# A change to a kernel

A Trainium2 kernel in raw Bass. Each change is traced through the code before it is run; then its result is given, and at the end why.

## The inputs

From the reference program:

~~~python
D_MODEL = 1024
BATCH = 1
SEQ = 256
DEPTH = 1
DEC_BATCH = 1
DEC_SEQ = 64
PAST_LEN = 512
CHUNK = 64
N_META = 16
H_R = 8
HEAD_R = 64
D_R = H_R * HEAD_R
LORA_W = 64
LORA_A = 64
LORA_G = 128
RWKV_IN = 3 * D_R + LORA_W + LORA_A + LORA_G
RWKV_SPLITS = (D_R, 2 * D_R, 3 * D_R, 3 * D_R + LORA_W, 3 * D_R + LORA_W + LORA_A)
LNX_EPS = 64e-5
H_F = 8
HEAD_F = 64
D_F = H_F * HEAD_F
FOX_IN = 3 * D_F + H_F
Q_BLOCK = 128
D_IN = RWKV_IN + FOX_IN
D_MIX = D_R + D_F
N_KEYS = 128
N_EXPERTS = N_KEYS * N_KEYS
PEER_HEADS = 8
PEER_TOPK = 16
D_KEY = 256
D_KEY_HALF = D_KEY // 2
PEER_BLOCK = 256
ALPHA = (2.0 * DEPTH) ** 0.25
BETA = (8.0 * DEPTH) ** -0.25
LN_EPS = 1e-5
kernel_name = 'rwkv7_fox_peer_streaming_step'
~~~

The reference program's inputs, by name, type and shape:

~~~text
x_prompt: float32 [1, 256, 1024]
x_sample: float32 [1, 64, 1024]
state_rwkv_shift: float32 [1, 1, 1, 1792]
state_rwkv_wkv: float32 [1, 1, 8, 64, 64]
cache_fox_k: float32 [1, 1, 512, 8, 64]
cache_fox_v: float32 [1, 1, 512, 8, 64]
cache_fox_logf: float32 [1, 1, 512, 8]
meta_tokens: float32 [16, 1024]
ln_in_g: float32 [1024]
ln_in_b: float32 [1024]
w_in: float32 [1, 1024, 3336]
rwkv_mix: float32 [1, 1792]
rwkv_w0: float32 [1, 512]
rwkv_w2: float32 [1, 64, 512]
rwkv_a0: float32 [1, 512]
rwkv_a2: float32 [1, 64, 512]
rwkv_g2: float32 [1, 128, 512]
rwkv_k_k: float32 [1, 512]
rwkv_k_a: float32 [1, 512]
rwkv_r_k: float32 [1, 8, 64]
rwkv_lnx_g: float32 [1, 512]
rwkv_lnx_b: float32 [1, 512]
fox_b_f: float32 [1, 8]
fox_norm_g: float32 [1, 512]
w_out: float32 [1, 1024, 1024]
ln1_g: float32 [1, 1024]
ln1_b: float32 [1, 1024]
peer_w_q: float32 [1, 1024, 2048]
peer_keys1: float32 [1, 128, 128]
peer_keys2: float32 [1, 128, 128]
peer_u: float32 [1, 16384, 1024]
peer_v: float32 [1, 16384, 1024]
ln2_g: float32 [1, 1024]
ln2_b: float32 [1, 1024]
~~~

## The kernel

This version passes the check below. Parts that the changes do not touch are left out, as marked.

~~~python
from contextlib import ExitStack
import numpy as np
import concourse.bass as bass
from concourse import mybir
ALU = mybir.AluOpType
ACT = mybir.ActivationFunctionType
AX_X = mybir.AxisListType.X
F32 = mybir.dt.float32
F32R = mybir.dt.float32r
U32 = mybir.dt.uint32
P = 128
D = 1024
KT = D // P
N_META, SEQ, DEC, PAST = 16, 256, 64, 512
TP = N_META + SEQ
T = TP + DEC
H, HD = 8, 64
NJ = H * HD // P
RW_TILES = 14
CH = 64
PADP = -(-TP // CH) * CH
TC = PADP + DEC
NG = TC // P
QB = 104
# ... lines 25 to 31 stand in the diff
XQ = 4
PH = 8
ALPHA = 2.0 ** 0.25
LN_EPS = 1e-5
LNX_EPS = 64e-5
# ... lines 37 to 40 left out
GIT = 12
NGR = T // 4
OH_SLOTS, GRID_BANKS = 4, 6
# ... lines 44 to 55 left out
I_K = V_ITEMS
I_Q = I_K + K_ITEMS
# ... lines 58 to 64 left out
UNITS = (PROMPT_UNITS[:12] + [("s", 0, 0), ("s", 1, 0)] + PROMPT_UNITS[12:18] + [("s", 2, 0), ("s", 3, 0)]
# ... lines 66 to 68 left out
def taken(f):
    act = FILL[f][0] in "GVF"
    return act, sum((x[0] in "GVF") == act for x in FILL[:f + 1])
# ... lines 72 to 86 left out
def unit_shape(u):
# ... lines 88 to 90 left out
    rows = min(QB, TP - QB * b)
    tiles = [(QB * i, min(QB, TP - QB * i)) for i in range(b + 1)]
    return rows, sum(n for _, n in tiles), tiles
def build(nc, xT, cols, wbig, wf, w2a2, g2, keysT, ckT, cv, clf, s0T, uT, vE,
          yT, wkvo, ko, vpo, vso, lfo, sho):
    ctx = ExitStack()
    with ctx:
# ... lines 98 to 105 left out
            def put(self, name, shape, dt=F32):
                n = int(np.prod(shape[1:])) * 4
                n = -(-n // 32) * 32
                t = at(name, shape, self.pos, dt)
                self.pos += n
                assert self.pos <= self.end, (name, self.pos - self.end)
                return t
# ... lines 113 to 153 left out
        pos = routing.put("pos", [P, 16], U32)
# ... lines 155 to 169 left out
        ones2 = last.put("ones2", [P, P])
        XF = last.put("XF", [P, KT, T])
        SQF = last.put("SQF", [P, KT, T])
        SDF = last.put("SDF", [P, T])
        m = Region(BASE, TAIL)
# ... lines 175 to 182 stand in the diff
        ones8_at = m.pos
        ones8 = m.put("ones8", [H, KEYS])
        w2s_at = m.pos
        w2s = m.put("w2s", [P, NJ * P])
        g2s = m.put("g2s", [P, NJ * P])
        wfl = at("wfl", [P, KT * H], m.pos, F32R)
# ... lines 189 to 197 left out
        DL = m.put("DL", [P, NJ, TC // CH])
        att_at = m.pos
# ... lines 200 to 206 left out
        pr = m.put("pr", [P, 2, KEYS])
        pt = m.put("pt", [P, 2, 5 * P])
        st = m.put("st", [P, 2, 4])
        att_end = m.pos
# ... lines 211 to 222 stand in the diff
        kN = g.put("kN", [P, H, HD])
# ... lines 224 to 229 stand in the diff
        o = Region(att_at + 2 * PH * T * 4, att_end)
        X1 = o.put("X1", [P, KT, T])
        SQ1 = o.put("SQ1", [P, KT, T])
        assert o.pos <= g.pos - 2 * KT * T * 4
        wring_at = m.pos
# ... lines 235 to 238 left out
        Zs = at("Zs", [P, 2, NJ, HD], m.pos)
        pb = m.put("pb", [P, 3, TC + 1])
        BH = [m.put("BH0", [P, TC]), m.put("BH1", [P, TC]), at("BH2", [P, TC], w2s_at), at("BH3", [P, TC], ones8_at)]
# ... lines 242 to 248 left out
        AR = r2.put("AR", [P, 2, NJ, TC])
        LS = r2.put("LS", [P, NJ, TC])
        PS = ctx.enter_context(nc.psum_tensor("PS", [P, 8, 512], F32))
# ... lines 252 to 267 left out
        s_fill, s_fill_act, s_fill_dve = (sem(x) for x in ("s_fill", "s_fill_act", "s_fill_dve"))
        s_nat, s_natev, s_A, s_Aev, s_tt, s_tn, s_tnev, s_nm, s_lx, s_xs, s_ly, s_up = (
            sem(x) for x in ("s_nat", "s_natev", "s_A", "s_Aev", "s_tt", "s_tn", "s_tnev", "s_nm", "s_lx", "s_xs",
                             "s_ly", "s_up"))
        s_akv, s_akvev, s_w1, s_w1ev, s_y1, s_y1ev, s_z, s_zev, s_ya, s_yaev, s_ms, s_stt, s_y, s_yev = (
            sem(x) for x in ("s_akv", "s_akvev", "s_w1", "s_w1ev", "s_y1", "s_y1ev", "s_z", "s_zev", "s_ya", "s_yaev",
                             "s_ms", "s_stt", "s_y", "s_yev"))
# ... lines 275 to 289 left out
        def col(name, k=0, n=1, rows=P):
            c = COLS[name] + k
            return colv[0:rows, c:c + n]
        def over(ap2, n):
            return ap2.unsqueeze(1).to_broadcast([ap2.shape[0], n, ap2.shape[1]])
# ... lines 295 to 298 left out
        def head(h):
            return h // 2, HD * (h % 2)
        def scaled(k, n, c):
            return c if isinstance(k, int) else k * n + c
# ... lines 303 to 308 stand in the diff
            sp.dma_start(colv[:], cols).then_inc(s_cols, 16)
            for q in range(XQ):
                ks = slice(KT // XQ * q, KT // XQ * (q + 1))
                sp.dma_start(xin[:, ks, :], xT[:, ks, :]).then_inc(s_x[q], 16)
# ... lines 313 to 344 left out
            for i in range(I_WO, N_ITEMS):
                load(i)
                if i == I_WO + RAWS - 1:
                    sp.wait_ge(s_stt, 6)
# ... lines 349 to 370 left out
        def _(pool):
            n = [0]
            def own(ins):
                n[0] += 1
                ins.then_inc(s_pool, 1)
                pool.wait_ge(s_pool, n[0])
            def select(t, pattern, op, base, cm, fill):
                own(nc.gpsimd.affine_select(out=t, in_=t, pattern=pattern, compare_op=op, fill=fill, base=base,
                                            channel_multiplier=cm))
            nc.gpsimd.memset(ones[:], 1.0 / D).then_inc(s_onesg, 1)
            own(nc.gpsimd.memset(ident[:], 0.0))
            select(ident[:], [[-1, P]], ALU.not_equal, 0, 1, 1.0)
            own(nc.gpsimd.memset(blk[:], 0.0))
# ... lines 384 to 401 stand in the diff
            own(nc.gpsimd.memset(amask[:], 0.0))
            select(amask[:], [[-1, P]], ALU.is_ge, 0, 1, NEG)
            own(nc.gpsimd.memset(keep[:], 1.0))
            own(nc.gpsimd.memset(keep[:, 0:TC:CH], 0.0))
            own(nc.gpsimd.memset(ones8[:], 1.0))
            own(nc.gpsimd.memset(qx[HD:KX, :, :], 0.0))
            select(qx[HD:KX, :, :], [[-1, H], [0, T]], ALU.not_equal, 0, 1, 1.0)
# ... lines 409 to 414 left out
            for dst, src in ((kx[HD:KX, :, 0:TP], lf[:, 3, 0:TP]), (kx[HD:KX, :, TP:T], lfs[:, 1, PAST:KEYS]),
                             (ckx[HD:KX, :, :], lfs[:, 1, 0:PAST])):
                nc.gpsimd.tensor_scalar(dst, over(src, H), -1.0, 0.0, ALU.mult, ALU.add).then_inc(s_negc, 1)
# ... lines 418 to 432 left out
            for gi in range(NG):
                for l in range(1, 6):
                    for hf in range(2):
                        if l == 1:
# ... lines 437 to 443 stand in the diff
            wlo_of(I_WO + 1)
            def lo(c, q):
                pool.wait_ge(s_hhi2, c + 1)
                cols_ = slice(256 * (q % 2), 256 * (q % 2) + 256)
# ... lines 448 to 453 left out
            select(identb[:], [[-1, P]], ALU.not_equal, 0, 1, 1.0)
            own(nc.gpsimd.iota(iotak[:], pattern=[[1, NK]], base=0, channel_multiplier=0,
                               allow_small_or_imprecise_dtypes=True))
            own(nc.gpsimd.iota(iota16[:], pattern=[[0, 16], [1, 16]], base=0, channel_multiplier=0,
# ... lines 458 to 465 left out
            k = slice(0, KT // 2)
            nc.gpsimd.tensor_tensor(H1s[:, k, :], H1h[:, k, :].bitcast(F32), H1l[:, k, :].bitcast(F32),
                                    ALU.add).then_inc(s_h1s, 1)
            def grids(k, q):
                g_ = q if by_dve(q) else q - 3
                if by_dve(q):
                    pool.wait_ge(s_oh, scaled(k, GIT, q + 1))
                    tok = bass.ds(scaled(k, 4 * GIT, 4 * q), 4)
                    nc.gpsimd.tensor_tensor(oh[q % OH_SLOTS][:, 1, :, :], oh[q % OH_SLOTS][:, 1, :, :], along(pairg[:, tok], NK),
                                            ALU.mult).then_inc(s_ohb_pool, 1)
                elif g_ >= 0 or not isinstance(k, int):
                    weigh(scaled(k, per(g_), before(g_) + 1), before(g_) % 2, scaled(k, 4 * GIT, 4 * g_))
            def weigh(n, slot, t0):
                pool.wait_ge(s_gev, n)
                w = W[:, :, bass.ds(t0, 4)].rearrange("p e t -> p t e")
                nc.gpsimd.tensor_tensor(w, gridv[:, slot, :].rearrange("p (t e) -> p t e", e=NI), w,
                                        ALU.mult).then_inc(s_w_pool, 1)
# ... lines 483 to 494 left out
        def _(act):
            n = [0]
            def own(ins):
                n[0] += 1
                ins.then_inc(s_act, 1)
                act.wait_ge(s_act, n[0])
            def A(out, in_, f, **kw):
                return nc.scalar.activation(out, in_, f, **kw)
# ... lines 503 to 509 left out
            def whi_of(i):
# ... lines 511 to 513 left out
                A(whi[i % HIS][:], raw[i % RAWS][:], ACT.Copy).then_inc(s_whi, 1)
            def evacuate(i):
                if i < V_ITEMS:
                    if i == V_ITEMS - 1:
                        act.wait_ge(s_item, V_ITEMS)
                        for b in range(NQB):
                            A(vp[0:QB, b, :], PS[0:QB, 4 + b, :], ACT.Copy).then_inc(s_vev, 1)
                        A(vs[HD:P, 4, :], PS[HD:P, 3 + NQB, :], ACT.Copy).then_inc(s_vev, 1)
# ... lines 522 to 524 left out
                if i < I_RW:
                    dst, j, scale = (kx, i - I_K, 1.0) if i < I_Q else (qx, i - I_Q, HD ** -0.5)
                    A(dst[0:HD, 2 * j, :], b[0:HD, 0:T], ACT.Copy, scale=scale)
                    A(dst[0:HD, 2 * j + 1, :], b[HD:P, 0:T], ACT.Copy, scale=scale).then_inc(s_pev, 1)
# ... lines 529 to 536 left out
                A(s[:, PADP + 1:TC + 1], b[:, TP:T], ACT.Copy).then_inc(s_pev, 1)
            def attention(s):
                if s < NU:
                    rows, keys, _ = unit_shape(UNITS[s])
# ... lines 541 to 544 left out
                    A(pr[0:rows, s % 2, 0:keys], flat(PS, 512 * b, keys)[0:rows], ACT.Exp,
                      bias=st[0:rows, s % 2, 1:2], accum_out=st[0:rows, s % 2, 2:3]).then_inc(s_exp, 1)
                if 1 <= s <= NU:
                    u = s - 1
                    rows, _, tiles = unit_shape(UNITS[u])
# ... lines 550 to 562 left out
                if s >= 2:
# ... lines 564 to 566 left out
                    if kind == "s":
                        A(oT[:, a, TP:T], PS[:, 6 + u % 2, 0:DEC], ACT.Copy).then_inc(s_oev, 1)
                    else:
                        rows = unit_shape(UNITS[u])[0]
                        j, o_ = head(a)
                        A(oT[o_:o_ + HD, j, QB * qb:QB * qb + rows], PS[o_:o_ + HD, 6 + u % 2, 0:rows],
                          ACT.Copy).then_inc(s_oev, 1)
# ... lines 574 to 577 left out
            A(wfh[:], wfs[:], ACT.Copy).then_inc(s_wfh, 1)
            for j in range(KT):
                act.wait_ge(s_ln, j + 1)
                A(hTh[:, j, :], hT[:, j, :], ACT.Copy).then_inc(s_hhi, 1)
# ... lines 582 to 588 left out
            def channels(r):
# ... lines 590 to 592 left out
                if r == 2:
                    act.wait_ge(s_xm, 2)
                    A(xm[:, 13, :], xm[:, 13, :], ACT.Sigmoid).then_inc(s_tanh, 1)
                    for j in range(NJ):
                        act.wait_ge(s_lora, 2 * j + 1)
                        A(AR[:, 0, j, :], PS[:, 6, 0:TC], ACT.Sigmoid, bias=col("w0", j)).then_inc(s_loev, 1)
                        act.wait_ge(s_lora, 2 * j + 2)
                        A(AA[:, j, :], PS[:, 7, 0:TC], ACT.Sigmoid, bias=col("a0", j)).then_inc(s_loev, 1)
                if 3 <= r < 3 + NJ:
# ... lines 602 to 605 left out
                    A(BH[j][:], xm[:, NJ + j, :], ACT.Square, scale=col("k_k", j)).then_inc(s_kksq, 1)
                if r == 4:
                    act.wait_ge(s_ls, 1)
                    A(AR[:, 1, :, :], LS[:], ACT.Exp, scale=CDEC).then_inc(s_d, 1)
                if r == 5:
                    act.wait_ge(s_lprev, 1)
                    A(AR[:, 0, :, :], AR[:, 0, :, :], ACT.Exp, scale=CDEC).then_inc(s_dprev, 1)
                if r == 6:
                    A(LS[:], LS[:], ACT.Exp, scale=-CDEC).then_inc(s_dprev, 1)
                if r == 8:
                    act.wait_ge(s_rn, NJ)
                    for j in range(NJ):
                        A(BH[j][:], BH[j][:], ACT.Sqrt).then_inc(s_kkrt, 1)
# ... lines 619 to 629 left out
            def fill(f):
                kind, x = kind_of(f - 1)
                if kind == "M":
                    act.wait_ge(s_fill_dve, taken(f - 1)[1])
                    A(GSQ[:], AR[:, 0, :, P * x:P * x + P], ACT.Square).then_inc(s_gsq, 1)
                if kind == "F":
                    act.wait_ge(s_fn, x + 1)
                    A(MXh[:, x, :], oT[:, x, :], ACT.Copy).then_inc(s_mxh, 1)
                kind, x = kind_of(f - 2)
                if kind == "V":
                    act.wait_ge(s_gy, x + 1)
                    A(MXh[:, NJ:KT, P * x:P * x + P], AR[:, 0, :, P * x:P * x + P], ACT.Copy).then_inc(s_mxh, 1)
# ... lines 642 to 645 left out
                if kind == "G":
                    A(xm[:, NJ + x, :], b[:, 0:TC], ACT.Copy).then_inc(s_fill_act, 1)
                if kind == "V":
                    A(GSD[:].rearrange("p j t -> p (j t)"), b, ACT.Sqrt, bias=LNX_EPS).then_inc(s_fill_act, 1)
                if kind == "F":
                    A(FSQ[:, x, :], b[:, 0:T], ACT.Sqrt, bias=1e-6).then_inc(s_fill_act, 1)
            act.wait_ge(s_oev, NU)
            act.wait_ge(s_out, 16 * (NQB + 4))
            for gi in range(NG):
                for k, dst in enumerate((vN, bN, kN, AX)):
                    act.wait_ge(s_nat, 4 * gi + k + 1)
                    if k == 0 and gi:
                        act.wait_ge(s_ya, gi)
                    src = PS[:, 6 + k % 2, :].rearrange("p (h c) -> p h c", c=HD)
# ... lines 660 to 667 stand in the diff
                if gi == 0:
                    A(FSQ[:], oT[:], ACT.Square).then_inc(s_osq, 1)
                for l in range(1, 6):
                    for hf in range(2):
# ... lines 672 to 686 stand in the diff
            act.wait_ge(s_gc, 1)
            A(GSQ[:], AR[:, 0, :, P * (NG - 1):TC], ACT.Square).then_inc(s_gsq, 1)
            act.wait_ge(s_fill, len(FILL) + 2)
            A(GSD[:].rearrange("p j t -> p (j t)"), PS[:, 7, :], ACT.Sqrt, bias=LNX_EPS).then_inc(s_fill_act, 1)
            act.wait_ge(s_gy, NG)
            for a, z, w in chunk_tokens(NG - 1):
                ins = A(MXh[:, NJ:KT, z:z + w], AR[:, 0, :, a:a + w], ACT.Copy)
# ... lines 694 to 699 left out
            for j in range(KT):
                act.wait_ge(s_ln, KT + j + 1)
                A(H1h[:, j, :], X1[:, j, :], ACT.Copy).then_inc(s_h1h, 1)
            def quarter(c, q, load):
# ... lines 704 to 707 left out
                A(hhiq[q % 4][:], hraw[q // 2 % 4][:, 256 * (q % 2):256 * (q % 2) + 256], ACT.Copy).then_inc(s_hhi2, 1)
            for i in range(I_WQ, N_ITEMS):
                if i > I_WQ:
# ... lines 711 to 713 left out
                    A(QT[:, q, :], PS[:, (i - 1) % 2, 0:T], ACT.Copy).then_inc(s_qev, 1)
            act.wait_ge(s_item, N_ITEMS)
            A(QT[:, 2 * PH - 1, :], PS[:, (N_ITEMS - 1) % 2, 0:T], ACT.Copy).then_inc(s_qev, 1)
            for c in range(4):
                quarter(c, c, 16)
            for k in range(12):
                act.wait_ge(s_scp, k + 1)
                A(scores[:, 512 * k:512 * k + 512], PS[:, 2 + k % 2, :], ACT.Copy).then_inc(s_scev, 1)
# ... lines 722 to 747 left out
            def gates(k, q):
                act.wait_ge(s_oh, scaled(k, GIT, q + 1))
                for x in range(4):
                    o_ = oh[q % OH_SLOTS][:, 1, x, :]
# ... lines 752 to 754 left out
            def fetch(k, g_):
# ... lines 756 to 758 left out
                A(gridv[:, before(g_) % 2, :], PS[:, 2 + g_ % GRID_BANKS, :], ACT.Copy).then_inc(s_gev, 1)
# ... lines 760 to 772 left out
            def down(e, s, load):
                if not isinstance(e, int) or e >= 2:
                    act.wait_ge(s_down, e * 2 - 2)
                A(Wh[s][:], W[:, bass.ds(e, 1), :].rearrange("p a t -> p (a t)"), ACT.Copy).then_inc(s_wh, 1)
                for b in range(2):
# ... lines 778 to 780 left out
                    A(hhv[2 * s + b][:], hraw[2 * s + b][:], ACT.Copy).then_inc(s_vhi, 1)
# ... lines 782 to 793 left out
        def _(pe):
            mm = nc.tensor.matmul
# ... lines 796 to 839 left out
            def scores_of(s):
                kind, a, qb = UNITS[s]
                rows, keys, tiles = unit_shape(UNITS[s])
# ... lines 843 to 852 left out
                for e in range(2):
                    h, o_ = 2 * a + e, HD * e
# ... lines 855 to 858 left out
            def transposes_of(u):
                kind = UNITS[u][0]
                rows, _, tiles = unit_shape(UNITS[u])
# ... lines 862 to 871 left out
            def values_of(u):
                kind, a, qb = UNITS[u]
                rows, _, tiles = unit_shape(UNITS[u])
# ... lines 875 to 881 left out
                for e in range(2 if kind == "s" else 1):
                    h = 2 * a + e if kind == "s" else a
                    o_ = head(h)[1]
# ... lines 885 to 924 left out
            def within(r):
                if 4 <= r < 4 + NJ:
# ... lines 927 to 929 left out
                    mm(PS[:, 7, 0:TC], blk[:], BH[j][:], start=True, stop=True).then_inc(s_n2, 1)
# ... lines 931 to 950 left out
            def fill(f):
                if f >= 2:
                    by_act, n = taken(f - 2)
                    pe.wait_ge(s_fill_act if by_act else s_fill_dve, n)
                kind, x = kind_of(f)
                b = PS[:, 6 + f % 2, :]
                if kind == "G":
                    pe.wait_ge(s_tanh, 2)
                    ins = mm(b[:, 0:TC], g2s[:, P * x:P * x + P], xm[:, 13, :], start=True, stop=True)
                if kind == "B":
                    ins = mm(b, blk[:], xm[:, 0:NJ, :].rearrange("p j t -> p (j t)")[:, 512 * x:512 * x + 512], start=True,
                             stop=True)
                if kind == "M":
                    pe.wait_ge(s_yev, 2 * x + 2)
                    ins = mm(b.rearrange("p (j t) -> p j t", j=NJ), blk[:], AR[:, 0, :, P * x:P * x + P], start=True, stop=True)
                if kind == "V":
                    pe.wait_ge(s_gsq, x + 1)
                    ins = mm(b, blk[:], GSQ[:].rearrange("p j t -> p (j t)"), start=True, stop=True)
                if kind == "F":
                    pe.wait_ge(s_osq, 1)
                    ins = mm(b[:, 0:T], blk[:], FSQ[:, x, :], start=True, stop=True)
                ins.then_inc(s_fill, 1)
            pe.wait_ge(s_oev, NU)
            for gi in range(NG):
                tok = slice(P * gi, P * gi + P)
# ... lines 976 to 1017 stand in the diff
                    for hf in range(2):
                        n = 10 * gi + 2 * (l - 1) + hf
                        pe.wait_ge(s_nm, n + 1)
                        if l == 1:
# ... lines 1022 to 1075 stand in the diff
                    cc = 2 * gi + c
                    s_in = cc if cc < 5 else 6
                    if c:
                        pe.wait_ge(s_stt, cc)
                    for h in range(H):
                        j, o_ = head(h)
# ... lines 1082 to 1087 stand in the diff
                                 Y1[o_:o_ + HD, j, CH * c:CH * c + CH], start=True, stop=True)
                    ins.then_inc(s_y, 1)
            FOX, RWKV = range(0, NJ), range(NJ, KT)
            pe.wait_ge(s_stt, 2 * NG)
            pe.wait_ge(s_yev, 2 * NG)
            mm(PS[:, 6, :].rearrange("p (j t) -> p j t", j=NJ), blk[:], AR[:, 0, :, P * (NG - 1):TC], start=True,
# ... lines 1094 to 1097 left out
            mm(PS[:, 7, :], blk[:], GSQ[:].rearrange("p j t -> p (j t)"), start=True, stop=True).then_inc(s_fill, 1)
# ... lines 1099 to 1107 left out
            mm(PS[:, MEAN_BANK, 0:T], ones[:], SD[:], start=True, stop=True).then_inc(s_mean, 1)
# ... lines 1109 to 1114 left out
            for tt, t0 in enumerate((0, P, T - P)):
                for k4 in range(4):
# ... lines 1117 to 1119 left out
                    for x in range(4):
                        q = 4 * k4 + x
                        ins = mm(PS[:, 2 + k % 2, P * x:P * x + P], QT[:, q, t0:t0 + P], kst[:, q % 2, :], start=True, stop=True)
# ... lines 1123 to 1189 left out
        def _(dve):
            v = nc.vector
            n = [0]
            def own(ins):
                n[0] += 1
                ins.then_inc(s_dve, 1)
                dve.wait_ge(s_dve, n[0])
            def tt(out, a, b, op):
                return v.tensor_tensor(out, a, b, op)
# ... lines 1199 to 1202 left out
            def norm_apply(n, X, out, sd, g_, b_, lo=None):
# ... lines 1204 to 1206 left out
                for j in range(KT + 3 if lo else KT + 1):
# ... lines 1208 to 1213 left out
                    if lo and j >= 3:
                        dst, hi, hi_done, done = lo
# ... lines 1216 to 1234 left out
            def maxima(u):
                rows, keys, _ = unit_shape(UNITS[u])
# ... lines 1237 to 1239 left out
            def probabilities(u):
                rows, keys, _ = unit_shape(UNITS[u])
# ... lines 1242 to 1246 left out
            def channels(h):
# ... lines 1248 to 1296 left out
                if h == 24:
                    tt(LS[:], k_, LS[:], ALU.mult).then_inc(s_prep, 1)
            for i in range(I_WO):
                if 2 <= i < I_RW:
                    wlo_of(i + 1)
                if i == V_ITEMS - 1:
# ... lines 1303 to 1307 left out
                    v.tensor_tensor_scan(lfs[:, 1, :], ones8[:], lfs[:, 0, :], 0.0, ALU.mult, ALU.add).then_inc(s_logf, 1)
# ... lines 1309 to 1343 left out
            def trailing(x):
                for a, z, w in chunk_tokens(x):
                    ins = tt(MXl[:, NJ:KT, z:z + w], AR[:, 0, :, a:a + w], MXh[:, NJ:KT, z:z + w].bitcast(F32), ALU.subtract)
                ins.then_inc(s_mxl, 1)
            def fill(f):
# ... lines 1349 to 1352 left out
                if kind == "B":
                    c = slice(512 * x, 512 * x + 512)
                    v.scalar_tensor_tensor(AA[:].rearrange("p j t -> p (j t)")[:, c], b, float(HD),
                                           v_.rearrange("p j t -> p (j t)")[:, c], ALU.mult, ALU.mult).then_inc(s_fill_dve, 1)
                if kind == "M":
                    y = AR[:, 0, :, P * x:P * x + P]
                    tt(y, y, b.rearrange("p (j t) -> p j t", j=NJ), ALU.subtract).then_inc(s_fill_dve, 1)
                if kind == "V":
                    dve.wait_ge(s_fill_act, taken(f)[1])
                    own(head_norm(x, False))
                if kind == "F":
                    dve.wait_ge(s_fill_act, taken(f)[1])
                    own(v.reciprocal(FSQ[:, x, :], FSQ[:, x, :]))
                    own(tt(oT[:, x, :], oT[:, x, :], FSQ[:, x, :], ALU.mult))
                    v.tensor_scalar(oT[:, x, :], oT[:, x, :], col("fnorm", x), None, ALU.mult).then_inc(s_fn, 1)
                kind, x = kind_of(f - 1)
                if kind == "V":
                    dve.wait_ge(s_fill_dve, taken(FILL.index("B2"))[1])
# ... lines 1371 to 1374 left out
                    tt(MXl[:, x, :], oT[:, x, :], MXh[:, x, :].bitcast(F32), ALU.subtract).then_inc(s_mxl, 1)
                kind, x = kind_of(f - 2)
                if kind == "V":
                    dve.wait_ge(s_gy, x + 1)
# ... lines 1379 to 1423 stand in the diff
                dve.wait_ge(s_yaev, gi + 1)
                for c in range(2):
                    cc = 2 * gi + c
                    s_to = cc + 1 if cc < 5 else 7
                    dve.wait_ge(s_ms, cc + 1)
                    own(tt(states[:, s_to, :, :], PS[:, c, 0:NJ * HD].rearrange("p (j v) -> p j v", j=NJ),
                           along(DL[:, :, cc], HD), ALU.mult))
                    tt(states[:, s_to, :, :], states[:, s_to, :, :], Zs[:, c, :, :], ALU.add).then_inc(s_stt, 1)
                    dve.wait_ge(s_y, cc + 1)
                    y = AR[:, 0, :, CH * cc:CH * cc + CH]
                    tt(y, y, PS[:, 2 + c, 0:NJ * CH].rearrange("p (j t) -> p j t", j=NJ), ALU.add).then_inc(s_yev, 1)
            dve.wait_ge(s_yev, 2 * NG)
            fill(len(FILL))
            dve.wait_ge(s_fill, len(FILL) + 1)
            y = AR[:, 0, :, P * (NG - 1):TC]
            tt(y, y, PS[:, 6, :].rearrange("p (j t) -> p j t", j=NJ), ALU.subtract).then_inc(s_gc, 1)
            dve.wait_ge(s_gc, 1)
            dve.wait_ge(s_fill_act, taken(len(FILL) - 1)[1] + 1)
# ... lines 1442 to 1446 left out
            for i in range(I_WO, I_WQ):
# ... lines 1448 to 1450 left out
                v.scalar_tensor_tensor(X1[:, i - I_WO, :], hT[:, i - I_WO, :], ALPHA, PS[:, i % 2, 0:T], ALU.mult,
                                       ALU.add).then_inc(s_wo, 1)
                k = i - I_WO
                if k:
# ... lines 1455 to 1457 left out
                    tt(SD[:], X1[:, 0, :] if k == 1 else SD[:], X1[:, k, :], ALU.add).then_inc(s_sum, 1)
# ... lines 1459 to 1515 left out
            tt(best[:], best[:], along(gsum[:], 16), ALU.mult).then_inc(s_routed, 1)
            for x, dst in enumerate((pair1, pair2, pairg)):
                dve.wait_ge(s_pt, x + 1)
                v.tensor_copy(dst[:, 0:2 * P], PS[:, 4 + x, 0:2 * P]).then_inc(s_pairs, 1)
                v.tensor_copy(dst[:, 2 * P:T], PS[:, 4 + x, 2 * P + 3 * P - T:3 * P]).then_inc(s_pairs, 1)
            def one_hots(k, q):
                if q >= OH_SLOTS or not isinstance(k, int):
                    dve.wait_ge(s_grid, scaled(k, GIT, q - (OH_SLOTS - 1)))
                tok = bass.ds(scaled(k, 4 * GIT, 4 * q), 4)
                tt(oh[q % OH_SLOTS][:], iotak[:].unsqueeze(1).unsqueeze(1).to_broadcast([P, 2, 4, NK]),
                   pair12[:, :, tok].unsqueeze(3).to_broadcast([P, 2, 4, NK]), ALU.is_equal).then_inc(s_oh, 1)
            def weigh(k, g_):
                dve.wait_ge(s_grid, scaled(k, GIT, g_ + 1))
                w = W[:, :, bass.ds(scaled(k, 4 * GIT, 4 * g_), 4)].rearrange("p e t -> p t e")
                tt(w, PS[:, 2 + g_ % GRID_BANKS, :].rearrange("p (t e) -> p t e", e=NI), w, ALU.mult).then_inc(s_w_dve, 1)
# ... lines 1531 to 1592 left out
    ins = {
        "xT": x.reshape(T, KT, P).transpose(2, 1, 0),
        "cols": cols,
        "wbig": np.stack(items),
        "wf": w_in[:, RW + 3 * DR:].reshape(KT, P, H).transpose(1, 0, 2).reshape(P, KT * H),
        "w2a2": np.concatenate([a["rwkv_w2"][0], a["rwkv_a2"][0]]),
# ... lines 1599 to 1630 left out
~~~

## The check

Each version is built for the chip and then run in the instruction-level simulator with its race detector on. The run must end, and the outputs must be finite and agree with the reference within bounds. A version can fail by a data race, a semaphore race, a deadlock, NaN or inf, wrong values, a read of memory that it has not written, or a refusal by the build. The simulator fills memory that was never written with NaN and refuses most reads of bytes that still belong to an earlier tile.

## Change 1, to the kernel above

~~~diff
--- before.py
+++ after.py
@@ -25,7 +25,6 @@
 NQB = -(-TP // QB)
 KEYS = PAST + DEC
 MEAN_BANK, VAR_BANK = 2, 3
-A_BANKS = ((0, 2), (4, 0))
 NORM_ORDER = [list(range(KT)), list(range(KT)), [2, 3, 0, 1, 4, 5, 6, 7]]
 KX = HD + H
 NK = 128
@@ -175,8 +174,8 @@
         ident = m.put("ident", [P, P])
         ones = m.put("ones", [P, P])
         blk = m.put("blk", [P, P])
-        causal = m.put("causal", [P, 2 * P])
-        lev = m.put("lev", [P, 6, P])
+        causal = m.put("causal", [P, 2 * CH])
+        lev = m.put("lev", [P, 6, CH])
         eye2 = m.put("eye2", [P, HD])
         amask = m.put("amask", [P, P])
         keep = m.put("keep", [P, TC])
@@ -211,12 +210,12 @@
         xin = at("xin", [P, KT, T], att_at + 24576)
         SQ0 = at("SQ0", [P, KT, T], att_at + 24576 + KT * T * 4)
         g = Region(att_at, att_end)
-        NR = g.put("NR", [P, H, 2 * P])
-        AK = g.put("AK", [P, H, 2 * P])
-        Tn = g.put("Tn", [P, H, P])
-        TT = g.put("TT", [P, H, P])
-        Xs = g.put("Xs", [P, H, P])
-        Nm = g.put("Nm", [P, 2, H // 2, P])
+        NR = g.put("NR", [P, 2, NJ, 2, CH])
+        AK = g.put("AK", [P, 2, NJ, 2, CH])
+        Tn = g.put("Tn", [P, 2, NJ, CH])
+        TT = g.put("TT", [P, 2, NJ, CH])
+        Xs = g.put("Xs", [P, 2, NJ, CH])
+        Nm = g.put("Nm", [P, 2, NJ, CH])
         AX = g.put("AX", [P, H, P])
         X12 = g.put("X12", [P, H, P])
         bN = g.put("bN", [P, H, HD])
@@ -224,6 +223,7 @@
         vN = g.put("vN", [P, H, HD])
         Y1 = g.put("Y1", [P, NJ, P])
         MT = g.put("MT", [P, 2, NJ, HD])
+        g.pos = att_at + 51200
         MXh = g.put("MXh", [P, KT, T], F32R)
         MXl = g.put("MXl", [P, KT, T], F32R)
         QT = at("QT", [P, 2 * PH, T], att_at)
@@ -303,6 +303,7 @@
         def weighed(eng):
             eng.wait_ge(s_w_pool, NGR // 3 * 2)
             eng.wait_ge(s_w_dve, NGR // 3)
+        CHUNKS = (slice(0, CH), slice(CH, P))
         block = ctx.enter_context(nc.Block())
         @block.sync
         def _(sp):
@@ -384,18 +385,18 @@
             for e in range(2):
                 own(nc.gpsimd.memset(blk[HD * e:HD * e + HD, HD * e:HD * e + HD], 1.0 / HD))
             own(nc.gpsimd.memset(causal[:], 1.0))
-            for e, base in ((0, -1), (1, 0)):
-                c = causal[:, P * e:P * e + P]
-                select(c, [[1, P]], ALU.is_ge, base, -1, 0.0)
-                own(nc.gpsimd.memset(c[0:CH, CH:P], 0.0))
             own(nc.gpsimd.memset(lev[:], 0.0))
-            for l in range(6):
-                b = 1 << l
-                v = lev[:, l, :].rearrange("p (g x b) -> p g x b", x=2, b=b)[:, :, 1, :]
-                own(nc.gpsimd.memset(v, 1.0))
-                pat = [[2 * b, P // (2 * b)], [0, b]]
-                select(v, [[-2 * b, P // (2 * b)], [0, b]], ALU.is_ge, 0, 1, 0.0)
-                select(v, pat, ALU.is_ge, b - 1, -1, 0.0)
+            for c in range(2):
+                rows = slice(CH * c, CH * c + CH)
+                for e, base in ((0, -1), (1, 0)):
+                    select(causal[rows, CH * e:CH * e + CH], [[1, CH]], ALU.is_ge, base, -1, 0.0)
+                for l in range(6):
+                    b = 1 << l
+                    v = lev[rows, l, :].rearrange("p (g x b) -> p g x b", x=2, b=b)[:, :, 1, :]
+                    own(nc.gpsimd.memset(v, 1.0))
+                    pat = [[2 * b, CH // (2 * b)], [0, b]]
+                    select(v, [[-2 * b, CH // (2 * b)], [0, b]], ALU.is_ge, 0, 1, 0.0)
+                    select(v, pat, ALU.is_ge, b - 1, -1, 0.0)
             own(nc.gpsimd.memset(eye2[:], 0.0))
             select(eye2[:], [[-1, HD]], ALU.not_equal, 0, 1, 1.0)
             select(eye2[:], [[-1, HD]], ALU.not_equal, -HD, 1, 1.0)
@@ -437,7 +438,7 @@
                             pool.wait_ge(s_Aev, 4 * gi + 2 * hf + 1)
                         if n_nm >= 2:
                             pool.wait_ge(s_lx, n_nm - 1)
-                        nc.gpsimd.tensor_tensor(Nm[:, hf, :, :], NR[:, 4 * hf:4 * hf + 4, 0:P], over(lev[:, l, :], 4),
+                        nc.gpsimd.tensor_tensor(Nm[:, hf, :, :], NR[:, hf, :, 0, :], over(lev[:, l, :], NJ),
                                                 ALU.mult).then_inc(s_nm, 1)
                         n_nm += 1
             wlo_of(I_WO)
@@ -660,8 +661,7 @@
                     A(dst[:, :, 0:HD], src, ACT.Copy).then_inc(s_natev, 1)
                 for hf in range(2):
                     act.wait_ge(s_tn, 2 * gi + hf + 1)
-                    A(Tn[:, 4 * hf:4 * hf + 4, :], PS[:, 4 + hf, :].rearrange("p (h c) -> p h c", c=P),
-                      ACT.Copy).then_inc(s_tnev, 1)
+                    A(Tn[:, hf].rearrange("p j c -> p (j c)"), PS[:, 4 + hf, 0:NJ * CH], ACT.Copy).then_inc(s_tnev, 1)
                     if hf == 0:
                         act.wait_ge(s_akv, gi + 1)
                         A(AX[:, :, HD:P], PS[:, 6, :].rearrange("p (h c) -> p h c", c=HD), ACT.Copy).then_inc(s_akvev, 1)
@@ -672,15 +672,15 @@
                         act.wait_ge(s_lx, 10 * gi + 2 * (l - 1) + hf + 1)
                         if l > 1 or gi:
                             act.wait_ge(s_ly, 10 * gi + 2 * (l - 1) + hf - 1)
-                        A(Xs[:, 4 * hf:4 * hf + 4, :], PS[:, hf, :].rearrange("p (h c) -> p h c", c=P),
-                          ACT.Copy).then_inc(s_xs, 1)
+                        A(Xs[:, hf].rearrange("p j c -> p (j c)"), PS[:, hf, 0:NJ * CH], ACT.Copy).then_inc(s_xs, 1)
                     fill(5 * gi + l - 1)
                 for hf in range(2):
                     act.wait_ge(s_w1, 2 * gi + hf + 1)
-                    A(X12[:, 4 * hf:4 * hf + 4, :], PS[:, hf, :].rearrange("p (h c) -> p h c", c=P),
+                    A(X12[:, hf::2, :], PS[:, hf, :].rearrange("p (h c) -> p h c", c=P),
                       ACT.Copy).then_inc(s_w1ev, 1)
                 act.wait_ge(s_ya, gi + 1)
-                A(AR[:, 0, :, P * gi:P * gi + P], PS[:, 7, :].rearrange("p (j t) -> p j t", j=NJ), ACT.Copy).then_inc(s_yaev, 1)
+                A(AR[:, 0, :, P * gi:P * gi + P].rearrange("p j (c t) -> p j c t", c=2),
+                  PS[:, 2:4, 0:NJ * CH].rearrange("p c (j t) -> p j c t", t=CH), ACT.Copy).then_inc(s_yaev, 1)
             fill(len(FILL))
             whi_of(I_WO)
             whi_of(I_WO + 1)
@@ -976,42 +976,39 @@
                 for k, src in enumerate(("v", "b", "k", "a")):
                     if k == 0:
                         pe.wait_ge(s_prep, 1)
-                        if gi:
-                            pe.wait_ge(s_zev, gi)
+                    if k < 2 and gi:
+                        by_act, n = taken(5 * gi - 2 + k if (5 * gi - 2) % 2 == k else 5 * gi - 1 - k)
+                        pe.wait_ge(s_fill_act if by_act else s_fill_dve, n)
                     if k >= 2:
                         pe.wait_ge(s_natev, 4 * gi + k - 1)
-                    if k == 1 and gi:
-                        pe.wait_ge(s_yaev, gi)
                     for j in range(NJ):
                         t = {"v": xm[:, 8 + j, tok], "b": BH[j][:, tok], "k": LS[:, j, tok], "a": AR[:, 0, j, tok]}[src]
                         ins = nc.tensor.transpose(PS[:, 6 + k % 2, P * j:P * j + P], t, ident[:])
                     ins.then_inc(s_nat, 1)
-                for hf in range(2):
-                    if gi and not hf:
-                        pe.wait_ge(s_stt, 2 * gi)
-                        pe.wait_ge(s_yev, 2 * gi)
-                    for x in range(2):
-                        if hf and x:
-                            pe.wait_ge(s_Aev, 4 * gi + 1)
-                        for hh in range(4):
-                            h = 4 * hf + hh
-                            j, o_ = head(h)
-                            src = LS[o_:o_ + HD, j, tok] if x else BH[j][o_:o_ + HD, tok]
-                            out = PS[:, A_BANKS[hf][x] + hh % 2, 256 * (hh // 2):256 * (hh // 2) + 256]
-                            ins = mm(out.rearrange("p (x t) -> p x t", x=2), src, AR[o_:o_ + HD, :, j, tok],
-                                     start=True, stop=True)
-                        ins.then_inc(s_A, 1)
+                if gi:
+                    pe.wait_ge(s_stt, 2 * gi)
+                    pe.wait_ge(s_yev, 2 * gi)
+                for x in range(2):
+                    for h in range(H):
+                        j, o_ = head(h)
+                        for c in range(2):
+                            t = slice(P * gi + CH * c, P * gi + CH * c + CH)
+                            src = LS[o_:o_ + HD, j, t] if x else BH[j][o_:o_ + HD, t]
+                            out = PS[CH * c:CH * c + CH, 2 * (h % 2) + x, 2 * CH * j:2 * CH * j + 2 * CH]
+                            ins = mm(out.rearrange("p (x t) -> p x t", x=2), src, AR[o_:o_ + HD, :, j, t], start=True, stop=True)
+                    ins.then_inc(s_A, 1)
                 def transpose_start(hf):
                     pe.wait_ge(s_tt, 2 * gi + hf + 1)
-                    for hh in range(4):
-                        ins = nc.tensor.transpose(PS[:, 4 + hf, P * hh:P * hh + P], TT[:, 4 * hf + hh, :], ident[:])
+                    for j in range(NJ):
+                        for r in CHUNKS:
+                            ins = mm(PS[r, 4 + hf, CH * j:CH * j + CH], TT[r, hf, j, :], eye2[r, :], start=True, stop=True)
                     ins.then_inc(s_tn, 1)
-                pe.wait_ge(s_Aev, 4 * gi + 3)
                 transpose_start(0)
                 pe.wait_ge(s_Aev, 4 * gi + 4)
                 pe.wait_ge(s_natev, 4 * gi + 4)
                 for h in range(H):
-                    ins = mm(PS[:, 6, HD * h:HD * h + HD], AK[:, h, 0:P], vN[:, h, :], start=True, stop=True)
+                    for r in CHUNKS:
+                        ins = mm(PS[r, 6, HD * h:HD * h + HD], AK[r, h % 2, h // 2, 0, :], vN[r, h, :], start=True, stop=True)
                 ins.then_inc(s_akv, 1)
                 transpose_start(1)
                 for l in range(1, 6):
@@ -1022,54 +1019,55 @@
                             pe.wait_ge(s_tnev, 2 * gi + hf + 1)
                         else:
                             pe.wait_ge(s_up, n - 1)
-                        for hh in range(4):
-                            ins = mm(PS[:, hf, P * hh:P * hh + P], Nm[:, hf, hh, :], Tn[:, 4 * hf + hh, :], start=True, stop=True)
+                        for j in range(NJ):
+                            for r in CHUNKS:
+                                ins = mm(PS[r, hf, CH * j:CH * j + CH], Nm[r, hf, j, :], Tn[r, hf, j, :], start=True, stop=True)
                         ins.then_inc(s_lx, 1)
                     for hf in range(2):
                         n = 10 * gi + 2 * (l - 1) + hf
                         pe.wait_ge(s_xs, n + 1)
-                        for hh in range(4):
-                            h = 4 * hf + hh
+                        for j in range(NJ):
                             if l < 5:
-                                mm(PS[:, 2 + hf, P * hh:P * hh + P], TT[:, h, :], Xs[:, h, :], start=True, stop=True)
-                            ins = mm(PS[:, 4 + hf, P * hh:P * hh + P], Xs[:, h, :], TT[:, h, :], start=True, stop=True)
+                                for r in CHUNKS:
+                                    mm(PS[r, 2 + hf, CH * j:CH * j + CH], TT[r, hf, j, :], Xs[r, hf, j, :], start=True, stop=True)
+                            for r in CHUNKS:
+                                ins = mm(PS[r, 4 + hf, CH * j:CH * j + CH], Xs[r, hf, j, :], TT[r, hf, j, :], start=True, stop=True)
                         ins.then_inc(s_ly, 1)
                     if l == 1:
                         pe.wait_ge(s_akvev, gi + 1)
                     fill(5 * gi + l - 1)
                 for hf in range(2):
                     pe.wait_ge(s_up, 10 * gi + 9 + hf)
-                    for hh in range(4):
-                        h = 4 * hf + hh
-                        ins = mm(PS[:, hf, P * hh:P * hh + P], TT[:, h, :], AX[:, h, :], start=True, stop=True)
+                    for j in range(NJ):
+                        for r in CHUNKS:
+                            ins = mm(PS[r, hf, P * j:P * j + P], TT[r, hf, j, :], AX[r, 2 * j + hf, :], start=True, stop=True)
                     ins.then_inc(s_w1, 1)
                 pe.wait_ge(s_w1ev, 2 * gi + 2)
                 for h in range(H):
                     j, o_ = head(h)
-                    ins = mm(PS[o_:o_ + HD, 2, P * j:P * j + P], X12[:, h, 0:HD], NR[:, h, P:2 * P], start=True, stop=True)
+                    for c, r in enumerate(CHUNKS):
+                        ins = mm(PS[o_:o_ + HD, 2 + c, CH * j:CH * j + CH], X12[r, h, 0:HD], NR[r, h % 2, j, 1, :], start=True, stop=True)
                 ins.then_inc(s_y1, 1)
-                for c in range(2):
-                    r = slice(CH * c, CH * c + CH)
-                    for h in range(H):
-                        j, o_ = head(h)
-                        ins = mm(PS[o_:o_ + HD, 3 + c, HD * j:HD * j + HD], X12[r, h, 0:HD], bN[r, h, :], start=True, stop=True)
+                for h in range(H):
+                    j, o_ = head(h)
+                    for c, r in enumerate(CHUNKS):
+                        out = PS[o_:o_ + HD, c, HD * j:HD * j + HD]
+                        ins = mm(out, X12[r, h, 0:HD], bN[r, h, :], start=True, stop=True)
                 ins.then_inc(s_y1, 1)
-                for f in (5 * gi + 3, 5 * gi + 4):
-                    by_act, n = taken(f)
-                    pe.wait_ge(s_fill_act if by_act else s_fill_dve, n)
-                for c in range(2):
-                    r = slice(CH * c, CH * c + CH)
-                    for h in range(H):
-                        j, o_ = head(h)
-                        out = PS[o_:o_ + HD, 5 + c, HD * j:HD * j + HD]
+                for h in range(H):
+                    j, o_ = head(h)
+                    for c, r in enumerate(CHUNKS):
+                        out = PS[o_:o_ + HD, 4 + c, HD * j:HD * j + HD]
                         mm(out, bN[r, h, :], X12[r, h, HD:P], start=True, stop=False)
                         ins = mm(out, kN[r, h, :], vN[r, h, :], start=False, stop=True)
                 ins.then_inc(s_z, 1)
+                pe.wait_ge(s_y1ev, 2 * gi + 1)
                 for h in range(H):
                     j, o_ = head(h)
-                    out = PS[o_:o_ + HD, 7, P * j:P * j + P]
-                    mm(out, X12[:, h, HD:P], NR[:, h, P:2 * P], start=True, stop=False)
-                    ins = mm(out, vN[:, h, :], AK[:, h, P:2 * P], start=False, stop=True)
+                    for c, r in enumerate(CHUNKS):
+                        out = PS[o_:o_ + HD, 2 + c, CH * j:CH * j + CH]
+                        mm(out, X12[r, h, HD:P], NR[r, h % 2, j, 1, :], start=True, stop=False)
+                        ins = mm(out, vN[r, h, :], AK[r, h % 2, j, 1, :], start=False, stop=True)
                 ins.then_inc(s_ya, 1)
                 pe.wait_ge(s_y1ev, 2 * gi + 2)
                 for c in range(2):
@@ -1082,6 +1080,8 @@
                         ins = mm(PS[o_:o_ + HD, c, HD * j:HD * j + HD], MT[o_:o_ + HD, c, j, :], states[o_:o_ + HD, s_in, j, :],
                                  start=True, stop=True)
                     ins.then_inc(s_ms, 1)
+                    if c == 0:
+                        pe.wait_ge(s_yaev, gi + 1)
                     for h in range(H):
                         j, o_ = head(h)
                         ins = mm(PS[o_:o_ + HD, 2 + c, CH * j:CH * j + CH], states[o_:o_ + HD, s_in, j, :],
@@ -1379,45 +1379,42 @@
                     dve.wait_ge(s_mxh, hi_count(f - 2))
                     trailing(x)
             for gi in range(NG):
+                def masked(hf, x, dst):
+                    dve.wait_ge(s_A, 2 * gi + x + 1)
+                    tt(dst[:, hf].rearrange("p j x t -> p j (x t)"), PS[:, 2 * hf + x, :].rearrange("p (j c) -> p j c", j=NJ),
+                       over(causal[:], NJ), ALU.mult).then_inc(s_Aev, 1)
+                if gi:
+                    dve.wait_ge(s_ya, gi)
                 for hf in range(2):
-                    for x, dst in enumerate((NR, AK)):
-                        dve.wait_ge(s_A, 4 * gi + 2 * hf + x + 1)
-                        if gi and hf == 0 and x == 0:
-                            dve.wait_ge(s_ya, gi)
-                        for b in range(2):
-                            h0 = 4 * hf + b
-                            ins = tt(dst[:, h0:h0 + 3:2, :], PS[:, A_BANKS[hf][x] + b, :].rearrange("p (h c) -> p h c", c=2 * P),
-                                     over(causal[:], 2), ALU.mult)
-                        ins.then_inc(s_Aev, 1)
+                    masked(hf, 0, NR)
                     dve.wait_ge(s_Aev, 4 * gi + 2 * hf + 1)
-                    hs = slice(4 * hf, 4 * hf + 4)
-                    own(tt(TT[:, hs, :], NR[:, hs, 0:P], over(lev[:, 0, :], 4), ALU.mult))
-                    tt(TT[:, hs, :], TT[:, hs, :], over(ident[:], 4), ALU.add).then_inc(s_tt, 1)
+                    own(tt(TT[:, hf], NR[:, hf, :, 0, :], over(lev[:, 0, :], NJ), ALU.mult))
+                    tt(TT[:, hf], TT[:, hf], over(eye2[:], NJ), ALU.add).then_inc(s_tt, 1)
+                    masked(hf, 1, AK)
                 for l in range(1, 6):
                     for hf in range(2):
-                        hs = slice(4 * hf, 4 * hf + 4)
                         dve.wait_ge(s_ly, 10 * gi + 2 * (l - 1) + hf + 1)
                         if l == 1:
                             dve.wait_ge(s_tt, 2 * gi + hf + 1)
                             dve.wait_ge(s_tnev, 2 * gi + hf + 1)
                         if l < 5:
-                            tt(Tn[:, hs, :], Tn[:, hs, :], PS[:, 2 + hf, :].rearrange("p (h c) -> p h c", c=P), ALU.add)
-                        tt(TT[:, hs, :], TT[:, hs, :], PS[:, 4 + hf, :].rearrange("p (h c) -> p h c", c=P),
+                            tt(Tn[:, hf], Tn[:, hf], PS[:, 2 + hf, 0:NJ * CH].rearrange("p (j c) -> p j c", c=CH), ALU.add)
+                        tt(TT[:, hf], TT[:, hf], PS[:, 4 + hf, 0:NJ * CH].rearrange("p (j c) -> p j c", c=CH),
                            ALU.add).then_inc(s_up, 1)
                     if l < 5:
                         dve.wait_ge(s_up, 10 * gi + 2 * l)
                     fill(5 * gi + l - 1)
                 dve.wait_ge(s_y1, 2 * gi + 1)
-                tt(Y1[:], PS[:, 2, :].rearrange("p (j t) -> p j t", j=NJ), AR[:, 1, :, P * gi:P * gi + P],
-                   ALU.add).then_inc(s_y1ev, 1)
+                tt(Y1[:].rearrange("p j (c t) -> p j c t", c=2), PS[:, 2:4, 0:NJ * CH].rearrange("p c (j t) -> p j c t", t=CH),
+                   AR[:, 1, :, P * gi:P * gi + P].rearrange("p j (c t) -> p j c t", c=2), ALU.add).then_inc(s_y1ev, 1)
                 dve.wait_ge(s_y1, 2 * gi + 2)
                 for c in range(2):
-                    ins = tt(MT[:, c, :, :], PS[:, 3 + c, 0:NJ * HD].rearrange("p (j k) -> p j k", k=HD), over(eye2[:], NJ),
-                             ALU.add)
+                    ins = tt(MT[:, c, :, :], PS[:, c, 0:NJ * HD].rearrange("p (j k) -> p j k", k=HD),
+                             over(eye2[:], NJ), ALU.add)
                 ins.then_inc(s_y1ev, 1)
                 dve.wait_ge(s_z, gi + 1)
                 for c in range(2):
-                    ins = tt(Zs[:, c, :, :], PS[:, 5 + c, 0:NJ * HD].rearrange("p (j v) -> p j v", j=NJ),
+                    ins = tt(Zs[:, c, :, :], PS[:, 4 + c, 0:NJ * HD].rearrange("p (j v) -> p j v", j=NJ),
                              along(DL[:, :, 2 * gi + c], HD), ALU.mult)
                 ins.then_inc(s_zev, 1)
                 dve.wait_ge(s_zev, gi + 1)
~~~

### Trace

1. Hunks in order.
- `A_BANKS` is removed.
- `causal` becomes [P,128] and `lev` [P,6,64]; later `m` offsets, `att_at` included, fall by 2048 B.
- `NR`, `AK`, `Tn`, `TT`, `Xs`, `Nm` are halved, indexed [parity, j]; `g.pos = att_at + 51200` precedes `MXh`.
- `CHUNKS` names partitions 0:64 and 64:128.
- Pool: masks are built per partition half; `Nm[:, hf]` comes from `NR[:, hf, :, 0, :]`.
- ACT: `Tn` from bank 4+hf, `Xs` and `X12[:, hf::2]` from bank hf, the `AR` copy from banks 2:4 instead of 7.
- PE: new fill waits at k<2; `s_zev` and `s_yaev` waits leave the transposes; A goes to bank 2*(h%2)+x, `s_A` twice per gi; the wait `s_Aev` 4gi+3 goes; the changed products after A are split by `r`; y1 in banks 2+c, MT in c, z in 4+c, ya in 2+c; new waits `s_y1ev` 2gi+1 and `s_yaev` gi+1.
- DVE: `masked`, new order NR, TT, AK per hf; banks follow PE.

2. Layout. Old sizes before `MXh`: 8192+8192+4096×3+4096 (`Nm`) = 32768, then `AX`, `X12` 8192, `bN`, `kN`, `vN` 6144, `Y1` 2048, `MT` 2048: 51200. The constant restores the old offset, so the `SQ1` assert sees the same `g.pos`. The new total is 16384+18432 = 34816, below 51200. `xin`, `QT` and `o` are relative to `att_at` and move with it.

3. Masks. The `causal` selects on rows 64:128 keep base -1/0 and multiplier -1 over 64 columns. They are right if the channel index counts from the operand's first partition. The passing line `select(qx[HD:KX, :, :], [[-1, H], [0, T]], ..., 0, 1, 1.0)` yields a diagonal on partitions 64..71 with base 0 only under that reading, since 64+i−h is never zero. The diagonal is needed to pick row h of `kx[HD:KX]`, so the index is relative. Each Pool step is wrapped in `own`.

4. `s_A` and `s_Aev`. PE increments after x=0 (banks 0, 2; value 2gi+1) and x=1 (banks 1, 3; 2gi+2). DVE: `masked(0,0)` reads bank 0 at 2gi+1, giving `s_Aev` 4gi+1; `masked(0,1)` bank 1, 4gi+2; `masked(1,0)` bank 2, 4gi+3; `masked(1,1)` bank 3, 4gi+4. The first read overlaps PE writes to banks 1 and 3 only. Pool's wait 4gi+2hf+1 matches `NR[:, hf]`. For gi=2 the values are 5, 6 and 9..12.

5. Bank 4 and 5 in `transpose_start`. Without the `s_Aev` 4gi+3 wait, is bank 4 still read? The last reader is DVE's `Zs` of gi−1, followed by `dve.wait_ge(s_zev, gi + 1)` and then `s_stt`; PE waits `s_stt` 2gi. A no longer writes bank 4. Closed.

6. Banks 6 and 7 at the transposes. gi=1: (5−2)%2=1, so k=0 waits `taken(4)` (bank 6) and k=1 `taken(3)` (bank 7). gi=2: 8%2=0, so k=0 waits `taken(8)` and k=1 `taken(9)`. Each matches `6 + f % 2`. z and ya left these banks, so dropping `s_zev` and `s_yaev` there leaves no reader uncovered. The `AR[:,0]` copy of gi−1 touches other tokens than `tok`.

7. Level loop. lx at l=1 overwrites bank hf, last read by `masked`; `pe.wait_ge(s_Aev, 4 * gi + 4)` precedes it, also covering banks 2 and 3 for ly. `Xs`, `Tn`, `TT` waits keep their counts with hf now meaning parity. `AX[r, 2*j+hf]` and `X12[:, hf::2]` both name heads 2j+hf.

8. Tail banks. y1 writes banks 2, 3 after `s_up` 10gi+10, issued behind the l=4 `Tn` add on DVE. MT writes banks 0, 1 after `s_w1ev` 2gi+2. z writes 4, 5 after the same `s_up`. ya rewrites 2, 3 after `s_y1ev` 2gi+1. ms rewrites bank c after `s_y1ev` 2gi+2. y rewrites 2+c after `s_yaev` gi+1, and DVE reads them after its own `s_yaev` wait. While ms writes bank 0, ACT reads 2 and 3 only. ACT's `s_yaev` needs only `s_ya`, which PE issues earlier, so no cycle forms. In z and ya each start/stop pair is adjacent, so no group's bits are cleared while open. Every evacuation of a changed product reads only written columns: 256, or 512 for A, akv and w1.

9. Row tiles sharing a bank. The Trainium skill, page "PSUM — Partial Sum Buffer", quotes that different row tiles cannot access one bank at the same time, and reports measured errors for one bank × quadrant. The new loops alternate `r` into one bank: `PS[r, hf, ...]` with operands on rows `r`. Rows 0:64 write quadrants 0-1, rows 64:128 quadrants 2-3. The quadrants are disjoint, and the same page has the hardware team allowing different quadrants at once. The retained ms loop, `PS[o_:o_+HD, c, ...]` from `MT[o_:o_+HD]`, has exactly this geometry. In y1, MT, z and ya the row tile is c and the bank carries c, so one bank sees one row tile. In A the row tile is `o_` and the bank carries h%2.

10. Row tile changes between phases. Do writes from different row tiles reach one bank × quadrant across phases with no semaphore between them?
- ya (row c, bank 2+c, all quadrants) then y (row `o_`): the `s_yaev` wait lies between.
- MT then ms: `s_y1ev` 2gi+2. w1 then MT: `s_w1ev`. y1 then ya: `s_y1ev`.
- ly then y1 and z: `s_up`. ms and y then the next A: `s_stt`, `s_yev`.
- z then `transpose_start`: step 5. A then lx: `s_Aev`.
- akv on bank 6 follows `s_natev` 4gi+4; the fill follows `s_akvev`.
Each pair is separated.

11. SBUF overwrites. `NR` and `AK` are rewritten after `dve.wait_ge(s_ya, gi)`, now ahead of the first `masked`; Pool's `Nm` reads finished before lx, which precedes ya. `TT` is rewritten after w1, also before `s_ya`. Does `masked(hf,1,AK)` directly behind the `TT` add conflict? They share no bytes. `eye2` is written by Pool and is now read earlier, by DVE in the `TT` add and by PE in `transpose_start`; PE is behind `s_tt`. The wait that publishes Pool's constants is left out; DVE read `lev` at this point before, and `eye2` is finished, under `own`, ahead of `amask`, which attention needs earlier.

12. Values and operands. The chunked blocks are the diagonal blocks of the old 128×128 matrices, whose cross-chunk parts were zero. `TT[r].T @ eye2[r]` is a transpose, since `eye2` holds an identity on each half. Both matmul operands start on the same partition; outputs start at 0 or 64. DVE inputs have at most one PSUM tensor. `PS[:, 2:4, ...]` spans two banks with three free dims; the skill page "Advanced Engine Details and Errata" states trn2 reads several banks in one instruction.

13. Weighing. No printed line leaves a hazard open and all counts agree. The riskiest new access is PE's y write into banks 2, 3 while ACT copies ya out, closed by `pe.wait_ge(s_yaev, gi + 1)`. Residual risk lies in the alternating row tiles of step 9, the relative channel index, and lines left out. The forecast is a pass.

Verdict before the run: it passes the check (chance of passing: 72 in 100).

### Result

The version passed the check.

## Why change 1 passed

A near version failed with a data race:

~~~text
PsumBankConflict: PSUM bank conflict (core 0): DVE READ(PS) and the earlier PE WRITE(PS) both use PSUM bank 2, partitions 0-31, and nothing orders them: the earlier instruction is PE instruction #1234 and engine DVE is only synchronized with PE instructions through #1221.
Prior Instruction I-4259 :  PE Matmult out=[dt.float32@PS_set+1472:[[4096, 64], [1, 64]]] in=[dt.float32@bN_154_set+384:[[512, 64], [1, 64]], dt.float32@X12_153_set+768:[[1024, 64], [1, 64]]] start_tensor_calc=True stop_tensor_calc=True tile_size=(64, 64) tile_position=(0, 0) 
[cut]
~~~

From that version to this one:

~~~diff
--- before.py
+++ after.py
@@ -681,5 +681,5 @@
                 act.wait_ge(s_ya, gi + 1)
                 A(AR[:, 0, :, P * gi:P * gi + P].rearrange("p j (c t) -> p j c t", c=2),
-                  PS[:, 4:6, NJ * CH:2 * NJ * CH].rearrange("p c (j t) -> p j c t", t=CH), ACT.Copy).then_inc(s_yaev, 1)
+                  PS[:, 2:4, 0:NJ * CH].rearrange("p c (j t) -> p j c t", t=CH), ACT.Copy).then_inc(s_yaev, 1)
             fill(len(FILL))
             whi_of(I_WO)
@@ -1052,5 +1052,5 @@
                     j, o_ = head(h)
                     for c, r in enumerate(CHUNKS):
-                        out = PS[o_:o_ + HD, 2 + c, NJ * CH + HD * j:NJ * CH + HD * j + HD]
+                        out = PS[o_:o_ + HD, c, HD * j:HD * j + HD]
                         ins = mm(out, X12[r, h, 0:HD], bN[r, h, :], start=True, stop=True)
                 ins.then_inc(s_y1, 1)
@@ -1062,8 +1062,9 @@
                         ins = mm(out, kN[r, h, :], vN[r, h, :], start=False, stop=True)
                 ins.then_inc(s_z, 1)
+                pe.wait_ge(s_y1ev, 2 * gi + 1)
                 for h in range(H):
                     j, o_ = head(h)
                     for c, r in enumerate(CHUNKS):
-                        out = PS[o_:o_ + HD, 4 + c, NJ * CH + CH * j:NJ * CH + CH * j + CH]
+                        out = PS[o_:o_ + HD, 2 + c, CH * j:CH * j + CH]
                         mm(out, X12[r, h, HD:P], NR[r, h % 2, j, 1, :], start=True, stop=False)
                         ins = mm(out, vN[r, h, :], AK[r, h % 2, j, 1, :], start=False, stop=True)
@@ -1080,4 +1081,6 @@
                                  start=True, stop=True)
                     ins.then_inc(s_ms, 1)
+                    if c == 0:
+                        pe.wait_ge(s_yaev, gi + 1)
                     for h in range(H):
                         j, o_ = head(h)
@@ -1407,5 +1410,5 @@
                 dve.wait_ge(s_y1, 2 * gi + 2)
                 for c in range(2):
-                    ins = tt(MT[:, c, :, :], PS[:, 2 + c, NJ * CH:NJ * CH + NJ * HD].rearrange("p (j k) -> p j k", k=HD),
+                    ins = tt(MT[:, c, :, :], PS[:, c, 0:NJ * HD].rearrange("p (j k) -> p j k", k=HD),
                              over(eye2[:], NJ), ALU.add)
                 ins.then_inc(s_y1ev, 1)
~~~

The tightest place is the tail of each `gi`, where y1, MT, z, ya, ms and y share banks 0 to 5 while DVE and ACT evacuate them. The deciding rule comes from the Trainium skill, page "PSUM — Partial Sum Buffer": two engines on one bank × quadrant collide even at disjoint columns. The message agrees with it.

The near version put MT at `PS[o_:o_ + HD, 2 + c, NJ * CH + HD * j:...]`, columns 256 upward of y1's banks. DVE reads `PS[:, 2:4, 0:NJ * CH]` for `Y1` after `dve.wait_ge(s_y1, 2 * gi + 1)`, which covers y1 only.

The message names a matmul on `bN` and `X12` with start and stop both set, at offset 1472 = 2×512 + 256 + 64×3. That is MT with c=0, j=3 on partitions 0-63. The DVE read is likely the `Y1` add. The 13 instructions from #1221 to #1234 fit h=6, c=0 being the 13th MT matmul.

This version writes MT to `PS[o_:o_ + HD, c, ...]`, banks 0 and 1, freed by `pe.wait_ge(s_w1ev, 2 * gi + 2)`. The original kernel likewise kept y1 in bank 2 and MT in `3 + c`. Only y1 touches banks 2 and 3 during the `Y1` read, and z goes to banks 4 and 5. Behaviour on the chip: not run.

The trace in hindsight. Step 8 decided it: y1 in banks 2 and 3, MT in 0 and 1 behind `s_w1ev` 2gi+2. It did not say outright that this separation protects the `Y1` read. Step 6 is false for k=1. The printed expression gives `taken(4)` for both k at gi=1 and `taken(8)` for both at gi=2, so the k=1 wait does not name the last fill of bank 7 (3, then 9), and the "all counts agree" of step 13 is too strong. As far as the printed lines show, bank 7 is still ordered by other waits: in the tail of the previous `gi` PE waits on `s_w1ev` and `s_y1ev`, which ACT and DVE raise only after their `fill` calls of that `gi`.

Step 11 rested on left-out lines for the wait that publishes `eye2`. Step 7 also relied on ACT's `Xs` waits, which were unchanged. Step 3 inferred the channel index from the `qx` select, and the matching values settle it for the simulator. The pass settles step 9's alternating row tiles for the checker only. On the chip that pattern was not run, and the skill's quoted guide forbids different row tiles sharing a bank at once.

To carry over. When matmul outputs are reassigned among PSUM banks, list for each VectorE or ScalarE evacuation the matmuls that TensorE issues after the increment it waits on. None of them may write the same bank × quadrant without a wait, even at other columns.
